# A change to a kernel

A Trainium2 kernel in Tile. Each change is traced through the code before it is run; then its result is given, and at the end why.

## The inputs

From the reference program:

~~~python
D_MODEL = 1024
BATCH = 1
SEQ = 512
DEPTH = 2
CHUNK = 64
Q_BLOCK = 128
HEAD_DIM = 128
N_MIX_HEADS = D_MODEL // HEAD_DIM
MIX_WIDTH = N_MIX_HEADS * HEAD_DIM
A_HEADS = N_MIX_HEADS // 2
B_HEADS = N_MIX_HEADS - A_HEADS
C_HEADS = N_MIX_HEADS // 2
D_HEADS = N_MIX_HEADS - C_HEADS
A_HALF = HEAD_DIM // 2
A_W = A_HEADS * HEAD_DIM
B_W = B_HEADS * HEAD_DIM
C_W = C_HEADS * HEAD_DIM
D_W = D_HEADS * HEAD_DIM
CONV_W = 4
ROPE_THETA = 10000.0
RMS_EPS = 1e-6
PLE_DIM = 256
N_GROUPS = 4
EXPERTS_PER_GROUP = 4
N_EXPERTS = N_GROUPS * EXPERTS_PER_GROUP
TOP_K_IN_GROUP = 2
EXPERT_FF = D_MODEL // 2
EVEN_SPLITS = (A_W, A_W, A_W, B_W, B_W, B_W, B_W, B_HEADS, B_HEADS)
ODD_SPLITS = (C_W, C_W, C_W, C_W, C_HEADS, C_HEADS, D_W, D_W, D_W, D_HEADS)
EVEN_IN = sum(EVEN_SPLITS)
ODD_IN = sum(ODD_SPLITS)
kernel_name = 'hybrid_chunk_causal_trunk'
_first_inputs = setup_inputs
_narrow_inputs = setup_inputs
~~~

The reference program's inputs, by name, type and shape:

~~~text
x: float32 [1, 512, 1024]
p: float32 [2, 1, 512, 256]
norm_mix: float32 [2, 1024]
norm_ffn: float32 [2, 1024]
norm_final: float32 [1024]
ab_w_in: float32 [1, 1024, 3592]
ab_w_out: float32 [1, 1024, 1024]
a_lam_q1: float32 [1, 64]
a_lam_k1: float32 [1, 64]
a_lam_q2: float32 [1, 64]
a_lam_k2: float32 [1, 64]
a_subln: float32 [1, 128]
b_conv: float32 [1, 4, 1024]
b_igate_bias: float32 [1, 4]
b_fgate_bias: float32 [1, 4]
b_norm: float32 [1, 128]
cd_w_in: float32 [1, 1024, 3596]
cd_w_out: float32 [1, 1024, 1024]
c_conv: float32 [1, 4, 1536]
c_a_log: float32 [1, 4]
c_dt_bias: float32 [1, 4]
c_norm: float32 [1, 128]
d_fgate_bias: float32 [1, 4]
moe_w_group: float32 [2, 1024, 4]
moe_b_group: float32 [2, 4]
moe_w_router: float32 [2, 1024, 16]
moe_b_router: float32 [2, 16]
moe_w_gate: float32 [2, 16, 1024, 512]
moe_w_up: float32 [2, 16, 1024, 512]
moe_w_down: float32 [2, 16, 512, 1024]
ple_w_gate: float32 [2, 1024, 1024]
ple_w_proj: float32 [2, 256, 1024]
~~~

## The kernel

This version passes the check below. Parts that the changes do not touch are left out, as marked.

~~~python
import math
from contextlib import ExitStack
import concourse.bass as bass
import concourse.tile as tile
from concourse import mybir
from concourse._compat import with_exitstack
F32 = mybir.dt.float32
F32R = mybir.dt.float32r
BF = mybir.dt.bfloat16
I32 = mybir.dt.int32
AF = mybir.ActivationFunctionType
OP = mybir.AluOpType
AX = mybir.AxisListType
S = 512
DM = 1024
T = 4
KD = 8
NH = 4
HD = 128
NE = 16
FF = 512
EPS = 1e-6
NEG = -1e30
NBLK = 23
C_ID, C_IOTA, C_I16, C_E128, C_ONE, C_PIDX, C_GLOB = 0, 128, 256, 272, 288, 289, 296
C_MT, C_CH, C_LT, C_SEL, C_LOAD = 296, 424, 552, 680, 896
C_MN, C_COS, C_SIN, C_EVEN = 1192, 1704, 2216, 1536
C_BAND, C_RST, C_MP, C_MS, C_MA, C_ODD, C_END = 2728, 3624, 4136, 4264, 4392, 1792, 4520
P_SUB, P_BN, P_CN, P_CB, P_CC, P_GE, P_GO, P_RB, P_END = 0, 1, 2, 3, 35, 83, 86, 89, 91
def _layer_units(layer):
    outs = lambda g: [("out", g, nh, hp) for nh in range(2) for hp in range(2)]
    if layer == 0:
        u = [("T", 2, k) for k in range(4)] + [("gates", 0)]
        for n in range(NH):
            u += [("F", 0, n), ("F", 1, n)]
        u += [("T", 5, k) for k in range(4)] + [("T", 6, k) for k in range(4)]
        for n in range(NH):
            u += [("F", 3, n), ("F", 4, n)]
            if n == 0:
                u += outs(0)
    else:
        u = [("T", 8, k) for k in range(4)] + [("gates", 1)]
        for n in range(NH):
            u += [("F", 0, n), ("F", 1, n), ("F", 2, n), ("F", 3, n)]
        for n in range(NH):
            u += [("F", 6, n), ("F", 7, n)]
            if n == 0:
                u += outs(0)
    u += outs(1)
    if len(u) % 2:
        u += [("pad",)]
    u += [("router", layer), ("p", layer), ("pp", 0), ("pp", 1)]
    for e in range(NE + 1):
        u += [(m, e, k) if e < NE else ("pad",) for m in ("gate", "up") for k in range(4)]
        u += [("down", e - 1, k) if e else ("pad",) for k in range(4)]
    for nh in range(2):
        u += [("pg", nh, k) for k in range(4)]
    return u
UNITS = _layer_units(0) + _layer_units(1)
FIRST = [UNITS.index(("router", l)) // 2 + 2 for l in range(2)]
@with_exitstack
def tile_hybrid_trunk(ctx, tc, x, wst, gains, small, lam, cst, out, stop=None):
    nc = tc.nc
    const = ctx.enter_context(tc.tile_pool(name="const", bufs=1))
    st = ctx.enter_context(tc.tile_pool(name="st", bufs=2))
    psm = ctx.enter_context(tc.tile_pool(name="psm", bufs=4, space=bass.MemoryType.PSUM))
    psw = ctx.enter_context(tc.tile_pool(name="psw", bufs=4, space=bass.MemoryType.PSUM))
    dram = ctx.enter_context(tc.tile_pool(name="dram", bufs=1, space=bass.MemoryType.DRAM))
    mm = nc.tensor.matmul
# ... lines 70 to 72 left out
    tt = nc.vector.tensor_tensor
    nc.scalar.preload_act_table_set("natural_log_exp_and_others")
    h = const.tile([128, T, DM], F32, name="h")
    for t in range(T):
        nc.sync.dma_start(out=h[:, t, :], in_=x[t * 128:(t + 1) * 128, :])
    sm = const.tile([128, P_END], F32, name="sm")
    nc.gpsimd.dma_start(out=sm, in_=small)
    cs = const.tile([128, C_GLOB], F32, name="cs")
    nc.gpsimd.dma_start(out=cs, in_=cst[:, :C_GLOB])
    ident = cs[:, C_ID:C_ID + 128]
    iota = cs[:, C_IOTA:C_IOTA + 128]
    epsc = const.tile([128, 1], F32, name="epsc")
    nc.vector.memset(epsc, EPS)
    onesm = const.tile([128, 128], F32, name="onesm")
    nc.vector.memset(onesm, 1.0)
    onesb = const.tile([128, 128], BF, name="onesb")
    nc.vector.memset(onesb, 1.0)
    identb = const.tile([128, 128], BF, name="identb")
    nc.vector.tensor_copy(identb, ident)
    maskc = const.tile([128, 128], BF, name="maskc")
    maskq = const.tile([128, 128], BF, name="maskq")
    ltri = const.tile([128, 128], BF, name="ltri")
    sel = const.tile([36, NH, 128], F32R, name="sel")
    with tc.tile_pool(name="cload", bufs=1) as cl:
        c2 = cl.tile([128, C_LOAD], F32, name="c2")
# ... lines 98 to 104 left out
        raw = None
        pools = None
    def weights(cx, raw, split):
        W.pools = (cx.enter_context(tc.tile_pool(name="rawp", bufs=raw)),
                   cx.enter_context(tc.tile_pool(name="wp", bufs=split)))
    def unit(kind, a=None):
        while UNITS[W.pos][0] == "pad":
            W.pos += 1
        assert UNITS[W.pos][0] == kind, (UNITS[W.pos], kind)
        c, half = divmod(W.pos, 2)
        if half == 0 or W.raw is None:
            W.raw = W.pools[0].tile([128, 2, 1024], F32, name="raw")
            nc.sync.dma_start(out=W.raw, in_=wst[c])
        src = W.raw[:, half, :]
        hi = W.pools[1].tile([128, 1024], F32R, name="whi")
        nc.scalar.copy(hi, src)
        lo = W.pools[1].tile([128, 1024], F32R, name="wlo")
        nc.vector.tensor_sub(lo, src, hi.bitcast(F32))
        W.pos += 1
        if a:
            return (hi.rearrange("p (a b) -> p a b", a=a), lo.rearrange("p (a b) -> p a b", a=a))
        return hi, lo
    def mm3(ps, l, r, start, stop):
        mm(ps, l[0], r[0], start=start, stop=False)
        mm(ps, l[0], r[1], start=False, stop=False)
        mm(ps, l[1], r[0], start=False, stop=stop)
    def norm_tile(pool, t, gbc):
        sq = pool.tile([128, DM], F32, name="nsq")
        ss = st.tile([128, 2], F32, name="nss", bufs=4)
        act(sq, h[:, t, :], AF.Square, accum_out=ss[:, 0:1])
        act(ss[:, 1:2], ss[:, 0:1], AF.Ln, bias=epsc, scale=1.0 / DM)
        act(ss[:, 0:1], ss[:, 1:2], AF.Exp, scale=-0.5)
        xn = pool.tile([128, DM], F32, name="xn")
        stt(xn, h[:, t, :], ss[:, 0:1], gbc, op0=OP.mult, op1=OP.mult)
        return xn
    def to_T(src, t, xt):
        for half in range(2):
            ps = psw.tile([128, 4, 128], F32, name="w")
            for d in range(4):
                k = 4 * half + d
                nc.tensor.transpose(ps[:, d, :], src[:, k * 128:(k + 1) * 128], ident)
            o = (slice(None), slice(4 * half, 4 * half + 4), slice(t * 128, (t + 1) * 128))
            nc.scalar.copy(xt[0][o], ps)
            nc.vector.tensor_sub(xt[1][o], ps, xt[0][o].bitcast(F32))
    def gain_bc(pool, i):
        g = pool.tile([128, DM], F32, name="gbc", bufs=1)
        nc.scalar.dma_start(out=g, in_=gains[i:i + 1, :].to_broadcast([128, DM]))
        return g
    def proj_f(xt, w):
        ps = psm.tile([128, S], F32, name="m")
        for k in range(KD):
            mm3(ps, (w[0][:, k, :], w[1][:, k, :]), (xt[0][:, k, :], xt[1][:, k, :]), k == 0, k == KD - 1)
        return ps
    def proj_t(xt, emit):
        w = [unit("T", 2) for _ in range(4)]
        for t in range(T):
            ps = psm.tile([128, 512], F32, name="m")
            c = slice(t * 128, (t + 1) * 128)
            for k in range(KD):
                wk = w[k // 2]
                mm3(ps, (xt[0][:, k, c], xt[1][:, k, c]), (wk[0][:, k % 2, :], wk[1][:, k % 2, :]), k == 0, k == 7)
            emit(t, ps)
    def values(xt, pool):
        v = [pool.tile([128, T, HD + 1], F32, name="v", bufs=6) for _ in range(NH)]
        for n in range(NH):
            nc.gpsimd.memset(v[n][:, :, HD:], 1.0)
        def emit(t, ps):
            for n in range(NH):
                nc.scalar.copy(v[n][:, t, :HD], ps[:, n * 128:(n + 1) * 128])
        proj_t(xt, emit)
        return v
    def conv_silu(tmp, ps, wcol, o, scale=1.0):
        acc = tmp()
        act(acc, ps, AF.Copy, scale=sm[:, wcol + 3:wcol + 4])
        for j in range(1, 4):
            stt(acc[:, j:], ps[:, :S - j], sm[:, wcol + 3 - j:wcol + 4 - j], acc[:, j:], op0=OP.mult, op1=OP.add)
        e = tmp()
        nc.gpsimd.tensor_scalar(e, acc, -80.0, None, op0=OP.max)
        act(e, e, AF.Exp, scale=-1.0)
        act(e, e, AF.Ln, bias=1.0)
        act(e, e, AF.Exp, scale=-1.0)
        stt(o, acc, scale, e, op0=OP.mult, op1=OP.mult)
    def rows_split(r, rows):
        nc.vector.memset(r.bitcast(F32), 0.0)
        nc.scalar.copy(r[0:4, :], rows)
        nc.vector.tensor_sub(r[32:36, :], rows, r[0:4, :].bitcast(F32))
    def bcast(rows, n, which=None):
        ps = psw.tile([128, S], F32, name="w")
        mm(ps, (sel if which is None else which)[:, n, :], rows, start=True, stop=True)
        return ps
    def log_sigmoid_rows(r4, ps, r0, bias):
        f, a = r4(), r4()
        ts(f, ps[r0:r0 + 4, :], bias, None, op0=OP.add)
        ts(a, f, -1.0, None, op0=OP.mult)
        tt(a, a, f, op=OP.max)
        act(a, a, AF.Exp, scale=-1.0)
        act(a, a, AF.Ln, bias=1.0)
        stt(f, f, 0.0, a, op0=OP.min, op1=OP.subtract)
        return f, a
    def cols_of(c, rows):
        ps = psw.tile([128, T, NH], F32, name="w")
        for t in range(T):
            nc.tensor.transpose(ps[:, t, :], rows[:, t * 128:(t + 1) * 128], ident[:4, :4])
        nc.vector.tensor_copy(c, ps)
    def mean_ln(tmp, src, scale):
        sq = tmp()
        act(sq, src, AF.Square)
        ps = psw.tile([128, S], F32, name="w")
        mm(ps, onesm, sq, start=True, stop=True)
        l = tmp()
        act(l, ps, AF.Ln, bias=epsc, scale=scale)
        return l
    def out_proj(mix):
        w = [unit("out", 2) for _ in range(4)]
        for t in range(T):
            c = slice(t * 128, (t + 1) * 128)
            for nh in range(2):
                ps = psm.tile([128, 512], F32, name="m")
                for j in range(4):
                    m, wk = mix[j], w[2 * nh + j // 2]
                    mm3(ps, (m[0][:, c], m[1][:, c]), (wk[0][:, j % 2, :], wk[1][:, j % 2, :]), j == 0, j == 3)
                r = slice(nh * 512, (nh + 1) * 512)
                tt(h[:, t, r], h[:, t, r], ps, op=OP.add)
    def softmax_block(p, ps, n):
        nm = st.tile([128, 4], F32, name="nm", bufs=6)
        nc.vector.reduce_max(nm[:, 0:1], ps[:, :n], axis=AX.X)
        ts(nm[:, 1:2], nm[:, 0:1], -1.0, None, op0=OP.mult)
        act(p[:, :n], ps[:, :n], AF.Exp, bias=nm[:, 1:2], accum_out=nm[:, 2:3])
        nc.vector.reciprocal(nm[:, 3:4], nm[:, 2:3])
        return p, nm[:, 3:4]
    def put_T(wt, p, i):
        ps = psw.tile([128, 4, 128], F32, name="w")
        for j in range(i + 1):
            nc.tensor.transpose(ps[:, j, :], p[:, j * 128:(j + 1) * 128], ident)
        nc.scalar.copy(wt[:, :i + 1, i * 128:(i + 1) * 128], ps[:, :i + 1, :])
    def pv(v, wt):
        o = psw.tile([128, S], F32, name="w")
        for j in range(T):
            mm(o[:, j * 128:], v[:, j, :HD], wt[:, j, j * 128:], start=(j == 0), stop=(j == T - 1))
        return o
    def norm_T(pool, gi):
        xt = (pool.tile([128, KD, S], F32R, name="xth"), pool.tile([128, KD, S], F32R, name="xtl"))
        with tc.tile_pool(name="np", bufs=2) as np_:
            g = gain_bc(np_, gi)
            for t in range(T):
                to_T(norm_tile(np_, t, g), t, xt)
        return xt
    def finish(pool, src):
        hi = pool.tile([128, S], F32R, name="mixh", bufs=5)
        lo = pool.tile([128, S], F32R, name="mixl", bufs=5)
        nc.scalar.copy(hi, src)
        nc.vector.tensor_sub(lo, src, hi.bitcast(F32))
        return hi, lo
    def even_mixer():
        with ExitStack() as cx:
            xp = cx.enter_context(tc.tile_pool(name="xp", bufs=1))
            weights(cx, 3, 5)
            xt = norm_T(xp, 0)
            mp = cx.enter_context(tc.tile_pool(name="mp", bufs=2))
            tmp = lambda: mp.tile([128, S], F32, name="tmp", bufs=8)
            ce = mp.tile([128, C_EVEN], F32, name="ce", bufs=1)
# ... lines 266 to 269 left out
            acol = mp.tile([128, T, NH], F32, name="acol", bufs=1)
            ecol = mp.tile([128, T, NH], F32, name="ecol", bufs=1)
            mrs = mp.tile([36, S], F32R, name="mrs", bufs=1)
            lmb = st.tile([128, 4], F32, name="lmb", bufs=1)
            sgain = st.tile([128, 1], F32, name="sgain", bufs=1)
            nlam = lmb[:, 2:3]
            lm = mp.tile([128, 4, 64], F32, name="lm", bufs=1)
            nc.gpsimd.dma_start(out=lm, in_=lam[None].to_broadcast([128, 4, 64]))
            lmt = mp.tile([128, 2, 64], F32, name="lmt", bufs=1)
# ... lines 279 to 285 left out
            va = values(xt, mp)
            gps = proj_f(xt, unit("gates", 8))
            r4 = lambda: tmp()[0:4, :]
            lf, ar = log_sigmoid_rows(r4, gps, 32, sm[32:36, P_GE:P_GE + 1])
            fc = r4()
# ... lines 291 to 303 left out
            for n in range(NH):
                qk = mp.tile([128, 2, S], F32, name="qk")
# ... lines 306 to 308 left out
                sw = mp.tile([128, 2, S], F32, name="sw", bufs=1)
# ... lines 310 to 314 left out
                wt = mp.tile([128, 4, S], F32, name="wt", bufs=1)
                for i in range(T):
                    nk = 128 * (i + 1)
                    pr = []
                    for m in range(2):
                        ps = psw.tile([128, S], F32, name="w")
# ... lines 321 to 324 left out
                    c1 = st.tile([128, 1], F32, name="c1", bufs=4)
# ... lines 326 to 332 left out
                stt(l, o, sgain, l, op0=OP.mult, op1=OP.mult)
                mix.append(finish(mp, l))
            vb = values(xt, mp)
            og = mp.tile([128, T, 512], F32, name="og", bufs=1)
            proj_t(xt, lambda t, ps: ts(og[:, t, :], ps, -80.0, None, op0=OP.max))
            act(og, og, AF.Exp, scale=-1.0)
            act(og, og, AF.Ln, bias=1.0)
            act(og, og, AF.Exp, scale=-1.0)
            mixb = []
            for n in range(NH):
                qk = mp.tile([128, 2, S], F32, name="qk")
                q, k = qk[:, 0, :], qk[:, 1, :]
                conv_silu(tmp, proj_f(xt, unit("F", 8)), P_CB + 4 * n, q)
                conv_silu(tmp, proj_f(xt, unit("F", 8)), P_CB + 4 * (NH + n), k, HD ** -0.5)
                if n == 0:
                    out_proj(mix)
                mb = bcast(mrs, n)
                at = mp.tile([128, 4, S], F32, name="wt", bufs=1)
                for j in range(T):
# ... lines 352 to 354 left out
                    ps = psw.tile([128, S], F32, name="w")
                    mm(ps[:, c], k[:, j * 128:(j + 1) * 128], q[:, c], start=True, stop=True)
                    tt(at[:, j, c], at[:, j, c], ps[:, c], op=OP.mult)
                nd = [psw.tile([128, 2, HD + 1], F32, name="w") for _ in range(2)]
# ... lines 359 to 362 left out
                dn = st.tile([128, 2, T], F32, name="dn")
# ... lines 364 to 379 left out
                ps = psw.tile([128, T, 128], F32, name="w")
                for t in range(T):
                    nc.tensor.transpose(ps[:, t, :], o3[:, t, :], ident)
                ps = ps.rearrange("p t d -> p (t d)")
                hi = mp.tile([128, S], F32R, name="mixh", bufs=5)
                lo = mp.tile([128, S], F32R, name="mixl", bufs=5)
                bn = sm[:, P_BN:P_BN + 1]
                act(hi, ps, AF.Copy, scale=bn)
                stt(lo, ps, bn, hi.bitcast(F32), op0=OP.mult, op1=OP.subtract)
                mixb.append((hi, lo))
            out_proj(mixb)
    def odd_mixer():
        with ExitStack() as cx:
            xp = cx.enter_context(tc.tile_pool(name="xp", bufs=1))
            weights(cx, 2, 5)
            xt = norm_T(xp, 2)
            mp = cx.enter_context(tc.tile_pool(name="mp", bufs=2))
            tmp = lambda: mp.tile([128, S], F32, name="tmp", bufs=16)
            co = mp.tile([128, C_ODD], F32, name="co", bufs=1)
            nc.gpsimd.dma_start(out=co, in_=cst[:, C_BAND:C_BAND + C_ODD])
            band = lambda i: co[:, 128 * i:128 * i + 128][:, None, :].to_broadcast([128, T, 128])
            rst = co[0:4, C_RST - C_BAND:C_RST - C_BAND + S]
            mpos = co[:, C_MP - C_BAND:C_MP - C_BAND + 128]
            mstr = co[:, C_MS - C_BAND:C_MS - C_BAND + 128]
            idb = ident[:, None, :].to_broadcast([128, T, 128])
            q3 = lambda a: a.rearrange("p (c i) -> p c i", c=T)
            blk = lambda a, c: a[:, c * 128:(c + 1) * 128]
            bcol = mp.tile([128, T, NH], F32, name="bcol", bufs=1)
            betc = mp.tile([128, T, NH], F32, name="betc", bufs=1)
            ktc = mp.tile([128, T, NH], F32, name="ktc", bufs=1)
            brs = mp.tile([36, S], F32R, name="brs", bufs=1)
            crs = mp.tile([36, S], F32R, name="crs", bufs=1)
            vd = values(xt, mp)
            gps = proj_f(xt, unit("gates", 8))
            r4 = lambda: tmp()[0:4, :]
            one4 = cs[0:4, C_ONE:C_ONE + 1].to_broadcast([4, S])
            ea = st.tile([4, 1], F32, name="ea", bufs=1)
            act(ea, sm[0:4, P_GO + 1:P_GO + 2], AF.Exp)
# ... lines 418 to 421 left out
            act(sa, sa, AF.Exp, scale=-1.0)
            act(sa, sa, AF.Ln, bias=1.0)
            stt(sp, sp, 0.0, sa, op0=OP.max, op1=OP.add)
            ts(sp, sp, ea, -1.0, op0=OP.mult, op1=OP.mult)
            nc.vector.tensor_tensor_scan(sa, rst, sp, 0.0, op0=OP.mult, op1=OP.add)
            cols_of(bcol, sa)
            rows_split(brs, sa)
            be = r4()
            ts(be, gps[32:36, :], -80.0, None, op0=OP.max)
# ... lines 431 to 436 left out
            lf, fc = log_sigmoid_rows(r4, gps, 64, sm[64:68, P_GO:P_GO + 1])
            nc.vector.tensor_tensor_scan(fc, one4, lf, 0.0, op0=OP.mult, op1=OP.subtract)
            rows_split(crs, fc)
            mix = []
            for n in range(NH):
                q, k, v = tmp(), tmp(), tmp()
                conv_silu(tmp, proj_f(xt, unit("F", 8)), P_CC + 4 * n, q)
                conv_silu(tmp, proj_f(xt, unit("F", 8)), P_CC + 4 * (NH + n), k)
                conv_silu(tmp, proj_f(xt, unit("F", 8)), P_CC + 4 * (2 * NH + n), v)
                gc = tmp()
# ... lines 447 to 452 left out
                dc = st.tile([128, 2, T], F32, name="dc")
# ... lines 454 to 465 left out
                ps = psw.tile([128, T, 128], F32, name="w")
                for c in range(T):
                    nc.tensor.transpose(ps[:, c, :], blk(k, c), ident)
                kt, kd = tmp(), tmp()
                tt(q3(kt), ps, col(ktc[:, :, n]), op=OP.mult)
                tt(q3(kd), ps, col(dc[:, 1, :]), op=OP.mult)
                ps = psw.tile([128, T, 128], F32, name="w")
                for c in range(T):
                    nc.tensor.transpose(ps[:, c, :], blk(v, c), ident)
                vt = tmp()
                tt(q3(vt), ps, col(betc[:, :, n]), op=OP.mult)
                ps = psw.tile([128, T, 128], F32, name="w")
                for c in range(T):
                    mm(ps[:, c, :], blk(k, c), blk(k, c), start=True, stop=True)
                for c in range(T):
                    stt(blk(gn, c), ps[:, c, :], betc[:, c, n:n + 1], blk(gn, c), op0=OP.mult, op1=OP.mult)
                ps = psw.tile([128, T, 128], F32, name="w")
# ... lines 483 to 485 left out
                ps = psw.tile([128, T, 128], F32, name="w")
# ... lines 487 to 492 left out
                ps = psw.tile([128, T, 128], F32, name="w")
# ... lines 494 to 496 left out
                for i in range(1, 7):
                    ps = psw.tile([128, T, 128], F32, name="w")
# ... lines 499 to 501 left out
                    if i < 6:
                        ps = psw.tile([128, T, 128], F32, name="w")
# ... lines 504 to 506 left out
                    ps = psw.tile([128, T, 128], F32, name="w")
                    for c in range(T):
                        mm(ps[:, c, :], blk(xs, c), blk(tv, c), start=True, stop=True)
                    tt(q3(tv), q3(tv), ps, op=OP.add)
                u, w = tmp(), tmp()
                ps = psw.tile([128, T, 128], F32, name="w")
                for c in range(T):
                    mm(ps[:, c, :], blk(kt, c), blk(tv, c), start=True, stop=True)
                nc.scalar.copy(q3(w), ps)
                ps = psw.tile([128, T, 128], F32, name="w")
                for c in range(T):
                    mm(ps[:, c, :], blk(tv, c), blk(vt, c), start=True, stop=True)
                nc.scalar.copy(q3(u), ps)
                o = psw.tile([128, T, 128], F32, name="w")
                sn = None
                for c in range(T):
                    if c:
                        ps = psw.tile([128, 128], F32, name="w")
# ... lines 525 to 528 left out
                    if c < T - 1:
                        ps = psw.tile([128, 128], F32, name="w")
                        mm(ps, blk(kd, c), blk(u, c), start=True, stop=True)
                        s2 = mp.tile([128, 128], F32, name="state")
# ... lines 533 to 547 left out
                mix.append(finish(mp, e))
            mixd = []
            for n in range(NH):
                q, k = tmp(), tmp()
                act(q, proj_f(xt, unit("F", 8)), AF.Copy, scale=HD ** -0.5)
                nc.scalar.copy(k, proj_f(xt, unit("F", 8)))
                if n == 0:
                    out_proj(mix)
                wt = mp.tile([128, 4, S], F32, name="wt", bufs=1)
                for i in range(T):
                    nk = 128 * (i + 1)
                    ps = psw.tile([128, S], F32, name="w")
# ... lines 560 to 564 left out
                    put_T(wt, p, i)
                o = pv(vd[n], wt)
                mixd.append(finish(mp, o))
            out_proj(mixd)
    yrow = dram.tile([NBLK * 128, DM], F32, name="yrow")
    xrow = dram.tile([S, DM], F32, name="xrow")
    def moe(cx, layer):
        kp_ = cx.enter_context(tc.tile_pool(name="kp", bufs=1))
        cw = kp_.tile([128, 2, T], F32, name="cw")
        rowf = kp_.tile([128, 2, T], F32, name="rowf")
        rowi = kp_.tile([128, 2, T], I32, name="rowi")
        exi = kp_.tile([1, 8], I32, name="exi")
        exf = kp_.tile([1, 8], F32, name="exf")
        tokf = kp_.tile([128, NBLK], F32, name="tokf")
        toki = kp_.tile([128, NBLK], I32, name="toki")
        pj = kp_.tile([128, T, DM], F32, name="pj")
        weights(cx, 5, 8)
        with tc.tile_pool(name="ro", bufs=1) as rp:
            xt = (rp.tile([128, KD, S], F32R, name="xth"), rp.tile([128, KD, S], F32R, name="xtl"))
            with tc.tile_pool(name="np", bufs=2) as np_:
# ... lines 585 to 590 left out
            ps = psm.tile([128, S], F32, name="m")
# ... lines 592 to 595 left out
            rl = rp.tile([20, S], F32, name="rl")
            ts(rl, ps[:20, :], sm[:20, P_RB + layer:P_RB + layer + 1], None, op0=OP.add)
            lp = psw.tile([128, T, 20], F32, name="w")
            for t in range(T):
                nc.tensor.transpose(lp[:, t, :], rl[:, t * 128:(t + 1) * 128], ident[:20, :20])
            lg = rp.tile([128, T, 20], F32, name="lg")
# ... lines 602 to 604 left out
            def first_max(v, w, ii, name):
                m = rp.tile([128, T], F32, name=name + "m")
                nc.vector.reduce_max(m, v, axis=AX.X)
                b = lambda a: a[:, :, None].to_broadcast([128, T, w])
                o = rp.tile([128, T, w], F32, name=name + "o")
                tt(o, v, b(m), op=OP.is_equal)
                tt(o, o, ii, op=OP.mult)
                f = rp.tile([128, T], F32, name=name + "f")
                nc.vector.tensor_reduce(f, o, axis=AX.X, op=OP.min)
                tt(o, ii, b(f), op=OP.is_equal)
                return m, o
            gm, go = first_max(lg[:, :, 0:4], 4, i4, "g")
            b4 = lambda a: a[:, :, None].to_broadcast([128, T, 4])
            pen = rp.tile([128, T, 4], F32, name="pen")
            ts(pen, go, -NEG, NEG, op0=OP.mult, op1=OP.add)
            ev = rp.tile([128, T, NE], F32, name="ev")
# ... lines 621 to 623 left out
            ev2 = rp.tile([128, T, NE], F32, name="ev2")
            stt(ev2, o1, 3 * NEG, ev, op0=OP.mult, op1=OP.add)
            m2, o2 = first_max(ev2, NE, i16, "b")
            ob = rp.tile([128, T, NE], BF, name="ob")
            tt(ob, o1, o2, op=OP.add)
            pp = psw.tile([128, T + 1, NE], F32, name="w")
# ... lines 630 to 635 left out
            pos = rp.tile([128, T + 1, NE], F32, name="pos")
            nc.vector.tensor_copy(pos, pp)
            ext = rp.tile([128, 2, NE], F32, name="ext")
# ... lines 639 to 645 left out
            rb = rp.tile([128, NE], F32, name="rb")
# ... lines 647 to 650 left out
            rw = rp.tile([128, 2, T, NE], F32, name="rw")
# ... lines 652 to 659 left out
            slot = rp.tile([128, 2, T], F32, name="slot")
            blkn = rp.tile([128, 2, T], F32, name="blkn")
            om = rp.tile([128, 2, T, NE], F32, name="om")
# ... lines 663 to 670 left out
            wh = rp.tile([128, 2 * T, 128], BF, name="wh")
            wb = rp.tile([128, 2 * T, 2, NBLK], BF, name="wb")
            eqb = rp.tile([128, 2 * T, NBLK], F32, name="eqb")
# ... lines 674 to 676 left out
            tp = psw.tile([128, NBLK], F32, name="w")
# ... lines 678 to 685 left out
            pt = rp.tile([128, T, 4], F32, name="pt")
            tt(pt, lg[:, :, 0:4], b4(gm), op=OP.subtract)
            act(pt, pt, AF.Exp)
            ptop = rp.tile([128, T], F32, name="ptop")
            nc.vector.reduce_sum(ptop, pt, axis=AX.X)
            nc.vector.reciprocal(ptop, ptop)
            ee = rp.tile([128, T], F32, name="ee")
            tt(ee, m2, m1, op=OP.subtract)
            act(ee, ee, AF.Exp)
            er = rp.tile([128, T], F32, name="er")
# ... lines 696 to 699 left out
            xe = rp.tile([1, 8, NE], F32, name="xe")
# ... lines 701 to 707 left out
            for t in range(T):
                c = slice(t * 128, (t + 1) * 128)
                for nh in range(2):
                    ps = psm.tile([128, 512], F32, name="m")
# ... lines 712 to 714 left out
        with tc.tile_pool(name="wk", bufs=2) as wk:
            def gather(idx):
                xg = wk.tile([128, DM], F32, name="xg", bufs=3)
                nc.gpsimd.indirect_dma_start(out=xg, out_offset=None, in_=xrow,
                                             in_offset=bass.IndirectOffsetOnAxis(ap=idx, axis=0))
                return xg
            def turned(xg, emit):
                for half in range(2):
                    ps = psw.tile([128, 4, 128], F32, name="w")
                    for d in range(4):
                        k = 4 * half + d
                        nc.tensor.transpose(ps[:, d, :], xg[:, k * 128:(k + 1) * 128], ident)
                    emit(slice(4 * half, 4 * half + 4), ps)
            def split_x(xg):
                eh = wk.tile([128, KD, 128], F32R, name="eh")
                el = wk.tile([128, KD, 128], F32R, name="el")
                def emit(k, ps):
                    nc.scalar.copy(eh[:, k, :], ps)
                    nc.vector.tensor_sub(el[:, k, :], ps, eh[:, k, :].bitcast(F32))
                turned(xg, emit)
                return eh, el
            def swiglu(g, u):
                s = wk.tile([128, FF], F32, name="sg")
                ts(s, g, -80.0, None, op0=OP.max)
                act(s, s, AF.Exp, scale=-1.0)
                act(s, s, AF.Ln, bias=1.0)
                act(s, s, AF.Exp, scale=-1.0)
                tt(s, s, g, op=OP.mult)
                tt(s, s, u, op=OP.mult)
                ps = psw.tile([128, 4, 128], F32, name="w")
                for f in range(4):
                    nc.tensor.transpose(ps[:, f, :], s[:, f * 128:(f + 1) * 128], ident)
                return ps
# ... lines 748 to 750 left out
            for e in range(NE + 1):
                if e < NE:
# ... lines 753 to 757 left out
                    for m in ("gate", "up"):
                        ps = psm.tile([128, FF], F32, name="m")
# ... lines 760 to 766 left out
                    hh = wk.tile([128, 4, 128], F32R, name="hh")
                    hl = wk.tile([128, 4, 128], F32R, name="hl")
# ... lines 769 to 771 left out
                if e:
                    yp = [psm.tile([128, 512], F32, name="m") for _ in range(2)]
# ... lines 774 to 778 left out
                    y = wk.tile([128, DM], F32, name="y", bufs=3)
# ... lines 780 to 784 left out
            cnt = st.tile([128, 1], F32, name="cnt", bufs=1)
            nc.vector.memset(cnt, 0.0)
            with tc.For_i(0, nx, 1) as xi:
                eq = wk.tile([128, NBLK], F32, name="eq", bufs=1)
                ef = wk.tile([128, 1], F32, name="ef", bufs=1)
                ei = wk.tile([1, 1], I32, name="ei", bufs=1)
                ti = wk.tile([128, 1], I32, name="ti", bufs=1)
# ... lines 792 to 799 left out
                for c in (0, 1, 2, 3, 10, 11):
                    r = W.pools[0].tile([128, 2, 1024], F32, name="raw")
                    nc.sync.dma_start(out=r, in_=wst[bass.ds(ex * 6 + (FIRST[layer] + c), 1)].rearrange("o p a b -> (o p) a b"))
                    wraw.append(r)
                xt_ = wk.tile([128, KD, 128], F32, name="xgt", bufs=1)
                turned(gather(ti), lambda k, ps: nc.vector.tensor_copy(xt_[:, k, :], ps))
                gu = []
                for m in range(2):
                    ps = psm.tile([128, FF], F32, name="m")
# ... lines 809 to 813 left out
                ht = wk.tile([128, 4, 128], F32, name="sg")
                nc.vector.tensor_copy(ht, ps)
                y = wk.tile([128, DM], F32, name="y", bufs=3)
                for nh in range(2):
                    ps = psm.tile([128, 512], F32, name="m")
# ... lines 819 to 825 left out
    def ple(cx, cw, rowi, pj):
        mp = cx.enter_context(tc.tile_pool(name="pl", bufs=1))
        xt = (mp.tile([128, KD, S], F32R, name="xth"), mp.tile([128, KD, S], F32R, name="xtl"))
        for t in range(T):
            for j in range(2):
                yg = mp.tile([128, DM], F32, name="yg", bufs=4)
# ... lines 832 to 836 left out
        for nh in range(2):
            w = [unit("pg", 2) for _ in range(4)]
            for t in range(T):
                ps = psm.tile([128, 512], F32, name="m")
# ... lines 841 to 844 left out
                s = mp.tile([128, 512], F32, name="sg", bufs=3)
# ... lines 846 to 852 left out
    def finish_h():
        for t in range(T):
            nc.sync.dma_start(out=out[t * 128:(t + 1) * 128, :], in_=h[:, t, :])
    for layer in range(2):
        (odd_mixer if layer else even_mixer)()
        if layer == 0:
            with tc.tile_pool(name="zp", bufs=1) as zp:
                zt = zp.tile([128, DM], F32, name="zt")
# ... lines 861 to 870 left out
    with tc.tile_pool(name="np", bufs=2) as np_:
# ... lines 872 to 874 left out
def _constants():
# ... lines 876 to 897 left out
    for i in range(7):
        b = 1 << i
        m = ((p // (2 * b)) == (f // (2 * b))) & ((p // b) % 2 == 1) & ((f // b) % 2 == 0)
        c[:, C_BAND + 128 * i:C_BAND + 128 * (i + 1)] = np.where(m, -1, 0)
    c[:, C_RST:C_RST + S] = (np.arange(S) % 128 != 0)[None, :]
    c[:, C_MP:C_MP + 128] = np.where(f < p, -1e30, 0)
    c[:, C_MS:C_MS + 128] = np.where(f < p, 0, 1e30)
    return c
def _pack(i):
# ... lines 907 to 910 left out
    for layer in range(2):
        w = f["ab_w_in"][0] if layer == 0 else f["cd_w_in"][0]
        wo = f["ab_w_out"][0] if layer == 0 else f["cd_w_out"][0]
        offs = np.concatenate([[0], np.cumsum(widths[layer])])
        kmaj = lambda a: a.reshape(a.shape[0] // 128, 128, a.shape[1]).transpose(1, 0, 2)
        for u in _layer_units(layer):
# ... lines 917 to 926 left out
            elif kind == "F":
                a = offs[u[1]] + 128 * u[2]
                o = kmaj(w[:, a:a + 128])
            elif kind == "out":
                half = u[1] if layer == 0 else u[1]
                r = half * 512 + u[3] * 256
                o = kmaj(wo[r:r + 256, u[2] * 512:(u[2] + 1) * 512])
            elif kind == "router":
                g = np.zeros((DM, 128), np.float32)
                g[:, :4] = f["moe_w_group"][layer]
# ... lines 937 to 971 left out
_NAMES = ["x", "wst", "gains", "small", "lam", "cst"]
def kernel(**inputs):
# ... lines 974 to 981 left out
    for name in _NAMES:
        a = _np.ascontiguousarray(packed[name])
        arrays[f"in_{name}_dram"] = a
        args.append(nc.dram_tensor(f"in_{name}_dram", a.shape, _mybir.dt.from_np(a.dtype), kind="ExternalInput").ap())
    args.append(nc.dram_tensor("out_0_dram", (S, DM), F32, kind="ExternalOutput").ap())
# ... lines 987 to 991 left out
~~~

## The check

Each version is built for the chip and then run in the instruction-level simulator with its race detector on. The run must end, and the outputs must be finite and agree with the reference within bounds. A version can fail by a data race, a semaphore race, a deadlock, NaN or inf, wrong values, a read of memory that it has not written, or a refusal by the build. The simulator fills memory that was never written with NaN and refuses most reads of bytes that still belong to an earlier tile. Tile gives a tile its slot at its first write; tiles of one tag take their slots in the order in which the code first writes them, while other ready work may be reordered; a deadlock over slots is found when the kernel is built. The race detector takes semaphore waits and drains, with what follows from them, as order. Queue order serves between TensorE's matmuls and transposes, except in the row-tile case below; on another engine it does not order a compute instruction's write after an earlier compute instruction's read, whatever the distance. It also counts as data races, when nothing orders them, two engines on one PSUM bank and 32-partition quadrant, reads included; two matmuls from different row tiles of one tiling mode into one bank and quadrant; and two Pool instructions in which different Q7 cores both read or both write the same 16 partitions, the cores being counted from each operand's start partition. A wait on an engine's compute instruction covers its earlier compute instructions. Most reads of SBUF or PSUM bytes last written under another tensor's name are refused, padding included.

## Change 1, to the kernel above

~~~diff
--- before.py
+++ after.py
@@ -25,10 +25,11 @@
 C_ID, C_IOTA, C_I16, C_E128, C_ONE, C_PIDX, C_GLOB = 0, 128, 256, 272, 288, 289, 296
 C_MT, C_CH, C_LT, C_SEL, C_LOAD = 296, 424, 552, 680, 896
 C_MN, C_COS, C_SIN, C_EVEN = 1192, 1704, 2216, 1536
-C_BAND, C_RST, C_MP, C_MS, C_MA, C_ODD, C_END = 2728, 3624, 4136, 4264, 4392, 1792, 4520
+C_BAND, C_MP, C_MS, C_ODD, C_END = 2728, 3624, 3752, 1152, 3880
 P_SUB, P_BN, P_CN, P_CB, P_CC, P_GE, P_GO, P_RB, P_END = 0, 1, 2, 3, 35, 83, 86, 89, 91
+ODD_ORDER = [("C", 0), ("C", 1), ("D", 0), ("C", 2), ("C", 3), ("D", 1), ("D", 2), ("D", 3)]
 def _layer_units(layer):
-    outs = lambda g: [("out", g, nh, hp) for nh in range(2) for hp in range(2)]
+    outs = lambda a, b: [("out", nh, p) for nh in range(2) for p in (a, b)]
     if layer == 0:
         u = [("T", 2, k) for k in range(4)] + [("gates", 0)]
         for n in range(NH):
@@ -36,17 +37,14 @@
         u += [("T", 5, k) for k in range(4)] + [("T", 6, k) for k in range(4)]
         for n in range(NH):
             u += [("F", 3, n), ("F", 4, n)]
-            if n == 0:
-                u += outs(0)
+        u += outs(0, 1) + outs(2, 3)
     else:
         u = [("T", 8, k) for k in range(4)] + [("gates", 1)]
-        for n in range(NH):
-            u += [("F", 0, n), ("F", 1, n), ("F", 2, n), ("F", 3, n)]
-        for n in range(NH):
-            u += [("F", 6, n), ("F", 7, n)]
-            if n == 0:
-                u += outs(0)
-    u += outs(1)
+        for kind, n in ODD_ORDER:
+            u += [("F", i, n) for i in ((0, 1, 2, 3) if kind == "C" else (6, 7))]
+            if (kind, n) == ("D", 1):
+                u += outs(0, 2)
+        u += outs(1, 3)
     if len(u) % 2:
         u += [("pad",)]
     u += [("router", layer), ("p", layer), ("pp", 0), ("pp", 1)]
@@ -164,8 +162,8 @@
                 wk = w[k // 2]
                 mm3(ps, (xt[0][:, k, c], xt[1][:, k, c]), (wk[0][:, k % 2, :], wk[1][:, k % 2, :]), k == 0, k == 7)
             emit(t, ps)
-    def values(xt, pool):
-        v = [pool.tile([128, T, HD + 1], F32, name="v", bufs=6) for _ in range(NH)]
+    def values(xt, pool, bufs):
+        v = [pool.tile([128, T, HD + 1], F32, name="v", bufs=bufs) for _ in range(NH)]
         for n in range(NH):
             nc.gpsimd.memset(v[n][:, :, HD:], 1.0)
         def emit(t, ps):
@@ -237,10 +235,17 @@
         for j in range(i + 1):
             nc.tensor.transpose(ps[:, j, :], p[:, j * 128:(j + 1) * 128], ident)
         nc.scalar.copy(wt[:, :i + 1, i * 128:(i + 1) * 128], ps[:, :i + 1, :])
+    def put_Tj(wt, p, i):
+        ps = psw.tile([128, 4, 128], F32, name="w")
+        for j in range(i + 1):
+            nc.tensor.transpose(ps[:, j, :], p[:, j * 128:(j + 1) * 128], ident)
+        for j in range(i + 1):
+            nc.scalar.copy(wt[j][:, i * 128:(i + 1) * 128], ps[:, j, :])
     def pv(v, wt):
         o = psw.tile([128, S], F32, name="w")
         for j in range(T):
-            mm(o[:, j * 128:], v[:, j, :HD], wt[:, j, j * 128:], start=(j == 0), stop=(j == T - 1))
+            w = wt[j] if isinstance(wt, list) else wt[:, j]
+            mm(o[:, j * 128:], v[:, j, :HD], w[:, j * 128:], start=(j == 0), stop=(j == T - 1))
         return o
     def norm_T(pool, gi):
         xt = (pool.tile([128, KD, S], F32R, name="xth"), pool.tile([128, KD, S], F32R, name="xtl"))
@@ -249,16 +254,16 @@
             for t in range(T):
                 to_T(norm_tile(np_, t, g), t, xt)
         return xt
-    def finish(pool, src):
-        hi = pool.tile([128, S], F32R, name="mixh", bufs=5)
-        lo = pool.tile([128, S], F32R, name="mixl", bufs=5)
+    def finish(pool, src, bufs=7):
+        hi = pool.tile([128, S], F32R, name="mixh", bufs=bufs)
+        lo = pool.tile([128, S], F32R, name="mixl", bufs=bufs)
         nc.scalar.copy(hi, src)
         nc.vector.tensor_sub(lo, src, hi.bitcast(F32))
         return hi, lo
     def even_mixer():
         with ExitStack() as cx:
             xp = cx.enter_context(tc.tile_pool(name="xp", bufs=1))
-            weights(cx, 3, 5)
+            weights(cx, 2, 5)
             xt = norm_T(xp, 0)
             mp = cx.enter_context(tc.tile_pool(name="mp", bufs=2))
             tmp = lambda: mp.tile([128, S], F32, name="tmp", bufs=8)
@@ -283,7 +288,7 @@
             stt(lmb[:, 2:3], lmb[:, 0:1], -1.0, lmb[:, 1:2], op0=OP.mult, op1=OP.add)
             ts(lmb[:, 2:3], lmb[:, 2:3], -lam_init, None, op0=OP.add)
             ts(sgain, sm[:, P_SUB:P_SUB + 1], 1.0 - lam_init, None, op0=OP.mult)
-            va = values(xt, mp)
+            va = values(xt, mp, 6)
             gps = proj_f(xt, unit("gates", 8))
             r4 = lambda: tmp()[0:4, :]
             lf, ar = log_sigmoid_rows(r4, gps, 32, sm[32:36, P_GE:P_GE + 1])
@@ -332,7 +337,7 @@
                 act(l, l, AF.Exp, scale=-0.5)
                 stt(l, o, sgain, l, op0=OP.mult, op1=OP.mult)
                 mix.append(finish(mp, l))
-            vb = values(xt, mp)
+            vb = values(xt, mp, 6)
             og = mp.tile([128, T, 512], F32, name="og", bufs=1)
             proj_t(xt, lambda t, ps: ts(og[:, t, :], ps, -80.0, None, op0=OP.max))
             act(og, og, AF.Exp, scale=-1.0)
@@ -344,7 +349,7 @@
                 q, k = qk[:, 0, :], qk[:, 1, :]
                 conv_silu(tmp, proj_f(xt, unit("F", 8)), P_CB + 4 * n, q)
                 conv_silu(tmp, proj_f(xt, unit("F", 8)), P_CB + 4 * (NH + n), k, HD ** -0.5)
-                if n == 0:
+                if n == NH - 1:
                     out_proj(mix)
                 mb = bcast(mrs, n)
                 at = mp.tile([128, 4, S], F32, name="wt", bufs=1)
@@ -381,8 +386,8 @@
                 for t in range(T):
                     nc.tensor.transpose(ps[:, t, :], o3[:, t, :], ident)
                 ps = ps.rearrange("p t d -> p (t d)")
-                hi = mp.tile([128, S], F32R, name="mixh", bufs=5)
-                lo = mp.tile([128, S], F32R, name="mixl", bufs=5)
+                hi = mp.tile([128, S], F32R, name="mixh", bufs=7)
+                lo = mp.tile([128, S], F32R, name="mixl", bufs=7)
                 bn = sm[:, P_BN:P_BN + 1]
                 act(hi, ps, AF.Copy, scale=bn)
                 stt(lo, ps, bn, hi.bitcast(F32), op0=OP.mult, op1=OP.subtract)
@@ -391,14 +396,13 @@
     def odd_mixer():
         with ExitStack() as cx:
             xp = cx.enter_context(tc.tile_pool(name="xp", bufs=1))
-            weights(cx, 2, 5)
+            weights(cx, 2, 4)
             xt = norm_T(xp, 2)
             mp = cx.enter_context(tc.tile_pool(name="mp", bufs=2))
-            tmp = lambda: mp.tile([128, S], F32, name="tmp", bufs=16)
+            tmp = lambda: mp.tile([128, S], F32, name="tmp", bufs=24)
             co = mp.tile([128, C_ODD], F32, name="co", bufs=1)
             nc.gpsimd.dma_start(out=co, in_=cst[:, C_BAND:C_BAND + C_ODD])
             band = lambda i: co[:, 128 * i:128 * i + 128][:, None, :].to_broadcast([128, T, 128])
-            rst = co[0:4, C_RST - C_BAND:C_RST - C_BAND + S]
             mpos = co[:, C_MP - C_BAND:C_MP - C_BAND + 128]
             mstr = co[:, C_MS - C_BAND:C_MS - C_BAND + 128]
             idb = ident[:, None, :].to_broadcast([128, T, 128])
@@ -409,7 +413,7 @@
             ktc = mp.tile([128, T, NH], F32, name="ktc", bufs=1)
             brs = mp.tile([36, S], F32R, name="brs", bufs=1)
             crs = mp.tile([36, S], F32R, name="crs", bufs=1)
-            vd = values(xt, mp)
+            vd = values(xt, mp, 4)
             gps = proj_f(xt, unit("gates", 8))
             r4 = lambda: tmp()[0:4, :]
             one4 = cs[0:4, C_ONE:C_ONE + 1].to_broadcast([4, S])
@@ -423,7 +427,8 @@
             act(sa, sa, AF.Ln, bias=1.0)
             stt(sp, sp, 0.0, sa, op0=OP.max, op1=OP.add)
             ts(sp, sp, ea, -1.0, op0=OP.mult, op1=OP.mult)
-            nc.vector.tensor_tensor_scan(sa, rst, sp, 0.0, op0=OP.mult, op1=OP.add)
+            for c in range(T):
+                nc.vector.tensor_tensor_scan(blk(sa, c), blk(one4, c), blk(sp, c), 0.0, op0=OP.mult, op1=OP.add)
             cols_of(bcol, sa)
             rows_split(brs, sa)
             be = r4()
@@ -437,8 +442,8 @@
             lf, fc = log_sigmoid_rows(r4, gps, 64, sm[64:68, P_GO:P_GO + 1])
             nc.vector.tensor_tensor_scan(fc, one4, lf, 0.0, op0=OP.mult, op1=OP.subtract)
             rows_split(crs, fc)
-            mix = []
-            for n in range(NH):
+            mix = {}
+            def mixer_c(n):
                 q, k, v = tmp(), tmp(), tmp()
                 conv_silu(tmp, proj_f(xt, unit("F", 8)), P_CC + 4 * n, q)
                 conv_silu(tmp, proj_f(xt, unit("F", 8)), P_CC + 4 * (NH + n), k)
@@ -466,14 +471,13 @@
                 ps = psw.tile([128, T, 128], F32, name="w")
                 for c in range(T):
                     nc.tensor.transpose(ps[:, c, :], blk(k, c), ident)
-                kt, kd = tmp(), tmp()
-                tt(q3(kt), ps, col(ktc[:, :, n]), op=OP.mult)
-                tt(q3(kd), ps, col(dc[:, 1, :]), op=OP.mult)
+                kt = tmp()
+                nc.scalar.copy(q3(kt), ps)
                 ps = psw.tile([128, T, 128], F32, name="w")
                 for c in range(T):
                     nc.tensor.transpose(ps[:, c, :], blk(v, c), ident)
                 vt = tmp()
-                tt(q3(vt), ps, col(betc[:, :, n]), op=OP.mult)
+                nc.scalar.copy(q3(vt), ps)
                 ps = psw.tile([128, T, 128], F32, name="w")
                 for c in range(T):
                     mm(ps[:, c, :], blk(k, c), blk(k, c), start=True, stop=True)
@@ -508,15 +512,19 @@
                     for c in range(T):
                         mm(ps[:, c, :], blk(xs, c), blk(tv, c), start=True, stop=True)
                     tt(q3(tv), q3(tv), ps, op=OP.add)
-                u, w = tmp(), tmp()
+                u, w, tb = tmp(), tmp(), tmp()
+                tt(q3(tb), q3(tv), col(betc[:, :, n]), op=OP.mult)
+                ps = psw.tile([128, T, 128], F32, name="w")
+                for c in range(T):
+                    mm(ps[:, c, :], blk(tb, c), blk(vt, c), start=True, stop=True)
+                nc.scalar.copy(q3(u), ps)
+                tt(q3(tv), q3(tv), col(ktc[:, :, n]), op=OP.mult)
                 ps = psw.tile([128, T, 128], F32, name="w")
                 for c in range(T):
                     mm(ps[:, c, :], blk(kt, c), blk(tv, c), start=True, stop=True)
                 nc.scalar.copy(q3(w), ps)
-                ps = psw.tile([128, T, 128], F32, name="w")
-                for c in range(T):
-                    mm(ps[:, c, :], blk(tv, c), blk(vt, c), start=True, stop=True)
-                nc.scalar.copy(q3(u), ps)
+                kd = tmp()
+                tt(q3(kd), q3(kt), col(dc[:, 1, :]), op=OP.mult)
                 o = psw.tile([128, T, 128], F32, name="w")
                 sn = None
                 for c in range(T):
@@ -545,15 +553,12 @@
                 act(e, e, AF.Exp, scale=-1.0)
                 stt(e, oo, sm[:, P_CN:P_CN + 1], e, op0=OP.mult, op1=OP.mult)
                 tt(e, e, gc, op=OP.mult)
-                mix.append(finish(mp, e))
-            mixd = []
-            for n in range(NH):
+                mix["C", n] = finish(mp, e, 5)
+            def mixer_d(n):
                 q, k = tmp(), tmp()
                 act(q, proj_f(xt, unit("F", 8)), AF.Copy, scale=HD ** -0.5)
                 nc.scalar.copy(k, proj_f(xt, unit("F", 8)))
-                if n == 0:
-                    out_proj(mix)
-                wt = mp.tile([128, 4, S], F32, name="wt", bufs=1)
+                wt = [tmp() for _ in range(T)]
                 for i in range(T):
                     nk = 128 * (i + 1)
                     ps = psw.tile([128, S], F32, name="w")
@@ -562,10 +567,14 @@
                     mm(ps[:, nk - 128:nk], identb, maskq, start=False, stop=True)
                     p, r = softmax_block(tmp(), ps, nk)
                     ts(p[:, :nk], p[:, :nk], r, None, op0=OP.mult)
-                    put_T(wt, p, i)
+                    put_Tj(wt, p, i)
                 o = pv(vd[n], wt)
-                mixd.append(finish(mp, o))
-            out_proj(mixd)
+                mix["D", n] = finish(mp, o, 5)
+            for kind, n in ODD_ORDER:
+                (mixer_c if kind == "C" else mixer_d)(n)
+                if (kind, n) == ("D", 1):
+                    out_proj([mix["C", 0], mix["C", 1], mix["D", 0], mix["D", 1]])
+            out_proj([mix["C", 2], mix["C", 3], mix["D", 2], mix["D", 3]])
     yrow = dram.tile([NBLK * 128, DM], F32, name="yrow")
     xrow = dram.tile([S, DM], F32, name="xrow")
     def moe(cx, layer):
@@ -899,7 +908,6 @@
         b = 1 << i
         m = ((p // (2 * b)) == (f // (2 * b))) & ((p // b) % 2 == 1) & ((f // b) % 2 == 0)
         c[:, C_BAND + 128 * i:C_BAND + 128 * (i + 1)] = np.where(m, -1, 0)
-    c[:, C_RST:C_RST + S] = (np.arange(S) % 128 != 0)[None, :]
     c[:, C_MP:C_MP + 128] = np.where(f < p, -1e30, 0)
     c[:, C_MS:C_MS + 128] = np.where(f < p, 0, 1e30)
     return c
@@ -928,9 +936,7 @@
                 a = offs[u[1]] + 128 * u[2]
                 o = kmaj(w[:, a:a + 128])
             elif kind == "out":
-                half = u[1] if layer == 0 else u[1]
-                r = half * 512 + u[3] * 256
-                o = kmaj(wo[r:r + 256, u[2] * 512:(u[2] + 1) * 512])
+                o = kmaj(wo[u[2] * 256:(u[2] + 1) * 256, u[1] * 512:(u[1] + 1) * 512])
             elif kind == "router":
                 g = np.zeros((DM, 128), np.float32)
                 g[:, :4] = f["moe_w_group"][layer]
~~~

### Trace

1. The hunks in diff order.
- Constants: C_RST and C_MA go, C_MP=3624, C_MS=3752, C_ODD=1152, C_END=3880; ODD_ORDER is new.
- `_layer_units`: `outs(a, b)` gives ("out", nh, p); the layer 0 outs move behind all F units; layer 1 follows ODD_ORDER.
- `values` takes `bufs` (tag "v").
- `put_Tj` is new (tag "w" in PSUM, a list of four tiles); `pv` accepts a list.
- `finish` takes `bufs`, default 7 (tags "mixh", "mixl").
- Even mixer: raw 3 to 2, "v" still 6, first `out_proj` at n == 3, mix tags at 7.
- Odd mixer: split 5 to 4, tmp 16 to 24, "v" 4, `rst` gone, four scans for one.
- `mixer_c`: kt and vt unscaled, new tb, kd made later.
- `mixer_d`: wt is four tmp tiles. Both mixers call `finish(..., 5)`; the driver loop runs ODD_ORDER.
- `_constants` loses the RST row; `_pack` takes out rows from u[2] and columns from u[1].

2. Constants. 2728 + 7*128 = 3624, +128 = 3752, +128 = 3880; 3880 - 2728 = 1152 = C_ODD. The slices `mpos` at 896..1024 and `mstr` at 1024..1152 lie within `co`. Whether a left-out line still names C_MA or C_RST cannot be seen; nothing is concluded from that.

3. Does the unit stream match the calls? Layer 0: B heads n=0..2 take two F units each, n=3 takes two, then `out_proj(mix)` takes four outs and `out_proj(mixb)` four. The list is F3,0 F4,0 ... F3,3 F4,3, outs(0,1), outs(2,3), so it matches. Layer 1: C takes F 0..3 (three printed calls, the fourth in left-out lines), D takes F 6 and 7, and after ("D",1) four outs. The total is the same in each layer (8 outs), so parity, the pad and FIRST are unchanged.

4. Are the out weights paired with the right heads? `w[2 * nh + j // 2]` with `outs(0, 2)` gives units (0,0),(0,2),(1,0),(1,2). For j=2, nh=1 this is index 3 = (1,2): rows 512..767, columns 512..1023, with j%2=0 the first 128 rows, D head 0. The list is [C0, C1, D0, D1], so it is right. outs(1,3) gives rows 256..511 and 768..1023, which are C2, C3, D2, D3. Layer 0 gives 0,1 and 2,3 in the natural order. Values agree.

5. Weight slots. In the odd mixer whi and wlo have 4 slots each. `proj_t` and `out_proj` hold exactly four units and read them after all four are written. The raw pool holds 2 tiles of two units each; a tile is released after the scalar copies and subtracts of its units. Neither needs a fifth slot.

6. Even mixer mix slots: 7. Writes in order are mix[0..3] (slots 1 to 4), then mixb[0], mixb[1], mixb[2] (slots 5 to 7). At n=3 `if n == NH - 1: out_proj(mix)` reads mix before mixb[3] is written. mixb[3], the eighth write, takes mix[0]'s slot, and mix[0]'s readers do not depend on mixb[3]. Seven slots suffice.

7. Odd mixer mix slots: does 5 suffice? `finish` allocates `hi = pool.tile([128, S], F32R, name="mixh", bufs=bufs)` with bufs=5 from both mixers. The first writes by ODD_ORDER are:
- C0: mixh slot 1
- C1: slot 2
- D0: slot 3
- C2: slot 4
- C3: slot 5
- D1: sixth write, no free slot.

Readers: C0, C1, D0 are read only by `out_proj([mix["C", 0], mix["C", 1], mix["D", 0], mix["D", 1]])`, which the code reaches after D1. C2 and C3 are read only by the last `out_proj`, after D2 and D3. So all five tiles are live when D1 needs a slot.

8. Could reordering free a slot first? C0's slot comes back when every reader of C0 is done: three matmuls at j=0 (two of its hi part, one of its lo) in each of the 8 (t, nh) groups. Each group writes a `psm` tile "m", which has 4 slots. The fifth group's first write needs one of the first four groups' tiles released, so that group's `tt(h[:, t, r], h[:, t, r], ps, op=OP.add)` must have run, and that follows the j=3 matmuls, which read `mix["D", 1]`. Those wait for `nc.scalar.copy(hi, src)` of D1, which waits for C0, C1 or D0. C1 and D0 have the same eight groups. C2 and C3 wait for D2 and D3, whose mixh writes come after D1's in tag order. Thus D1's copy waits for C0's release, which waits for group 4's matmuls, which wait for the add of one of groups 0 to 3, which waits for D1's copy. The cycle holds for any reordering. "mixl" has the same counts.

9. Is the pool perhaps larger than 5? All odd-mixer uses of the tags pass 5, and `mp` is opened afresh in `odd_mixer`, so the 7 of the even mixer does not carry over.

10. Space. Even: raw falls by 8 KiB (3 to 2 tiles of 8 KiB), mix rises by 2*2*2 = 8 KiB; the sum does not change. Odd: tmp +16 KiB against wt -8, wp -8, "v" -4.03, co -2.5; it shrinks. No refusal for space follows.

11. Scans. `one4` is a broadcast of one column over S; `blk` takes 128 of it. Each scan starts at 0.0 with state = 1*state + sp, which is the former reset at columns 0, 128, 256, 384. The four write disjoint parts of `sa`. `blk` is defined above this place.

12. mixer_c algebra. Formerly u = tvᵀ(β·v), β per partition; now tb = β·tv and u = tbᵀ v, equal. w = (ktc·k)ᵀ tv becomes kᵀ(ktc·tv), equal. `tv` is rewritten in place after tb read it, a dependency that is tracked. kd = kt·dc holds the old product and is written before `mm(ps, blk(kd, c), ...)`. Sound.

13. mixer_d. wt[j] is written for columns i*128 with j ≤ i, that is columns j*128 onward over i=0..3; `pv` reads `w[:, j * 128:]`, exactly those. q, k, four wt and one p per i take 10 tmp over the loop, of 24. No unwritten read.

14. Weighing: units, values, space and reads hold on the printed lines. The one fault is the sixth mix tile in a five-slot tag, certain on every schedule and found when the kernel is built, before any simulation. The forecast is a deadlock over slots.

Verdict before the run: it deadlocks (chance of passing: 3 in 100).

### Result

The version deadlocked.

~~~text
DeadlockException: Deadlock detected!
Tile raw_8660 (needed by I-8661, InstDMACopy from kernel.py::115) is waiting for a slot of tag 'raw' (without tag= or offset=, a tile's tag is its name) of pool 'rawp' (bufs=2); all of that tag's slots are held by raw_8365, raw_8515.
Tile whi_8485 (needed by I-8486, InstTensorCopy from kernel.py::118) is waiting for a slot of tag 'whi' (without tag= or offset=, a tile's tag is its name) of pool 'wp' (bufs=4); all of that tag's slots are held by whi_8351, whi_8357, whi_8361, whi_8367.
Tile m_8427 (needed by I-8428, InstMatmult from kernel.py::126) is waiting for a slot of tag 'm' (without tag= or offset=, a tile's tag is its name) of pool 'psm' (bufs=4); all of that tag's slots are held by m_8371, m_8385, m_8399, m_8413.
Tile mixh_8347 (needed by I-8349, InstTensorCopy from kernel.py::260) is waiting for a slot of tag 'mixh' (without tag= or offset=, a tile's tag is its name) of pool 'mp' (bufs=5); all of that tag's slots are held by mixh_6827, mixh_7237, mixh_7382, mixh_7792, mixh_8202.
If the tiles on a line above must be live at the same time, raise bufs= for their tag or give some of them another tag.
  line 993, in kernel: with _tile.TileContext(nc) as tc:
~~~

## Trying a fix

Steps 7 and 8 found it: `mixh_8347` is D1's high half, and the five holders, `mixh_6827` to `mixh_8202`, are C0, C1, D0, C2, C3. The `m`, `whi` and `raw` lines follow from the stalled `out_proj`. Both tags need a sixth slot; ODD_ORDER can stay.

~~~diff
--- before.py
+++ after.py
@@ -554,5 +554,5 @@
                 stt(e, oo, sm[:, P_CN:P_CN + 1], e, op0=OP.mult, op1=OP.mult)
                 tt(e, e, gc, op=OP.mult)
-                mix["C", n] = finish(mp, e, 5)
+                mix["C", n] = finish(mp, e, 6)
             def mixer_d(n):
                 q, k = tmp(), tmp()
@@ -570,5 +570,5 @@
                     put_Tj(wt, p, i)
                 o = pv(vd[n], wt)
-                mix["D", n] = finish(mp, o, 5)
+                mix["D", n] = finish(mp, o, 6)
             for kind, n in ODD_ORDER:
                 (mixer_c if kind == "C" else mixer_d)(n)
~~~

Six slots hold C0, C1, D0, C2, C3 and D1, so the first `out_proj` can finish; D2 and D3 then reuse four returned slots. Two more tiles of 2 KiB add 4 KiB per partition, below the roughly 6.5 KiB that the odd mixer gave up. The remaining risk is a fault hidden behind the deadlock, in left-out readers of `tmp` or in the rewritten algebra of `mixer_c`; a pass is likely. Chance of passing: 88 in 100.

The patched version passed the check.

The run confirms that a sixth slot in both tags cures the fault for the check and that the check finds no second fault behind it; the patched version was not run on a chip. The patch adds no order and keeps `ODD_ORDER`; it gives up 4 KiB per partition. Placing ("D", 1) before ("C", 2) would instead lower the count of live tiles to four, within the five slots; that was not run. The forecast's "four returned slots" is loose: per tag, D2 and D3 need two of the four.

## Why change 1 failed

The rule comes from the check: tiles of one tag are first written in code order, and each needs a free slot. When all slots are held and the release of every holder waits, directly or through other work, for the next tile, the build finds a deadlock.

Before the change, five slots were enough. The odd mixer wrote the four C tiles, and `if n == 0: out_proj(mix)` stood ahead of the first D head's `finish`. That `out_proj` needed none of the later tiles, so it could always end and give its slots back.

On a chip. The build stops while the instructions are being ordered, so no program exists and nothing reaches a chip.

The trace in hindsight. Steps 7 and 8 decided it: the sixth write into a five-slot tag, and the four "m" slots that stop C0 from being freed early.

Step 7 is false where it says C0, C1 and D0 "are read only by" the first `out_proj`, and C2 and C3 only by the last: `finish` also reads hi in `nc.vector.tensor_sub(lo, src, hi.bitcast(F32))`. Step 8's list of C0's readers leaves out the same read. That reader ends early, so the count of five live tiles and the cycle stand.

Step 2 left open whether an unseen line still names C_MA or C_RST; step 3 relied on left-out lines for C's fourth F unit. The patched version, which differs from the failing one only in the two `finish` calls, settles those doubts, with the even mixer's seven slots and the space, for this check.

To carry over. When a change reorders producers, moves the consumer that frees their tiles, or lowers `bufs`, count the first writes of each tag up to that consumer's last input; the tag's `bufs` must hold all of those tiles that cannot be released before that input is written, with the input itself, six here against 5.
